# A change to a kernel

A Trainium2 kernel in Tile. Each change is traced through the code before it is run; then its result is given, and at the end why.

## The inputs

From the reference program:

~~~python
D_MODEL = 1024
BATCH = 1
SEQ = 256
DEPTH = 2
HEAD_DIM = 64
MEM_HEADS = 4
MEM_WIDTH = MEM_HEADS * HEAD_DIM
SB_HEADS = (D_MODEL - MEM_WIDTH) // (2 * HEAD_DIM)
MOBA_HEADS = SB_HEADS
SB_WIDTH = SB_HEADS * HEAD_DIM
MOBA_WIDTH = MOBA_HEADS * HEAD_DIM
MIX_WIDTH = SB_WIDTH + MOBA_WIDTH + MEM_WIDTH
IN_COLS = 4 * SB_WIDTH + 4 * MOBA_WIDTH + 2 * MEM_WIDTH
MEM_LEN = 256
SB_BLOCK = 128
MOBA_BLOCK = 256
MOBA_TOPK = 3
MOBA_Q_CHUNK = 64
ROPE_THETA = 500000.0
ROPE_DIMS = HEAD_DIM // 4
NORM_EPS = 1e-6
NEG_INF = -1e30
kernel_name = "hybrid_stickbreak_moba_memxattn"
_drawn_inputs = setup_inputs
def setup_inputs(seed: int = 0) -> dict:
    key = jax.random.key(seed)
    ks = jax.random.split(key, 8)
    x = jax.random.normal(ks[0], (BATCH, SEQ, D_MODEL), jnp.float32)
    mem = jax.random.normal(ks[1], (BATCH, MEM_LEN, D_MODEL), jnp.float32)
    norm_g = 1.0 + 0.02 * jax.random.normal(ks[2], (DEPTH, D_MODEL), jnp.float32)
    w_in = jax.random.normal(ks[3], (DEPTH, D_MODEL, IN_COLS), jnp.float32) * D_MODEL ** -0.5
    mem_norm_g = 1.0 + 0.02 * jax.random.normal(ks[4], (DEPTH, D_MODEL), jnp.float32)
    w_mem_kv = jax.random.normal(ks[5], (DEPTH, D_MODEL, 2 * MEM_WIDTH), jnp.float32) * D_MODEL ** -0.5
    w_out = jax.random.normal(ks[6], (DEPTH, MIX_WIDTH, D_MODEL), jnp.float32) * MIX_WIDTH ** -0.5
    final_norm_g = 1.0 + 0.02 * jax.random.normal(ks[7], (D_MODEL,), jnp.float32)
    return {"x": x, "mem": mem, "norm_g": norm_g, "w_in": w_in, "mem_norm_g": mem_norm_g,
            "w_mem_kv": w_mem_kv, "w_out": w_out, "final_norm_g": final_norm_g}
def setup_inputs(seed=0):
    import zlib
    import numpy as np
    out = dict(_drawn_inputs(seed))
    spreads = {}
    factors = {'norm_g': 5.072, 'mem_norm_g': 8.0, 'final_norm_g': 2.868}
    for name, (base, spread) in spreads.items():
        noise = np.random.default_rng([zlib.crc32(name.encode()), seed]).standard_normal(out[name].shape)
        drawn = base * np.exp(spread * noise) if base else spread * noise
        out[name] = __import__('jax').numpy.asarray(drawn.astype(out[name].dtype))
    for name, factor in factors.items():
        out[name] = (out[name] * factor).astype(out[name].dtype)
    return out
~~~

## The kernel

This version passes the check below.

~~~python
from contextlib import ExitStack
import concourse.bass as bass
import concourse.tile as tile
from concourse import mybir
from concourse._compat import with_exitstack
F32 = mybir.dt.float32
FR = mybir.dt.float32r
BF = mybir.dt.bfloat16
AF = mybir.ActivationFunctionType
OP = mybir.AluOpType
AX = mybir.AxisListType
PSUM = bass.MemoryType.PSUM
DEPTH = 2
D = 1024
KT = 8
SBH = 6
MEMH = 4
EPS = 1e-6
CH = 768
COLS = {"sb_q": (0, 384), "sb_k": (384, 384), "sb_v": (768, 384), "sb_g": (1152, 384),
        "mb_q": (1536, 384), "mb_k": (1920, 384), "mb_v": (2304, 384), "mb_g": (2688, 384),
        "mem_q": (3072, 256), "mem_g": (3328, 256)}
LEAD = 8
RAW = 5
KORD = (0, 1, 2, 6, 7, 3, 4, 5)
LAT_SAME, LAT_CROSS = 130.0, 240.0
P_H0 = -8
P_RX = 1
P_M0 = -4
P_RM = -4
P_M1 = 4
URG = 2
X0_AT = 6
X1_AT = 9
CST_AT = 7
MK_POS = 3
MEM_AT = 1
ORDER = (["sb_q", "sb_k", "sb_v", "mem_q", "mb_q", "mb_k", "mb_v"],) * 2
GATES = (("sb", ((0, 1, 2),)), ("mem", ((0, 1),)), ("mb", ((0, 1), (2,))))
SLACK_PE = 60.0
SLACK = 120.0
def _free(ap):
    n = 1
    for d in ap.shape[1:]:
        n *= d
    return n
class Res:
    def __init__(self, items):
        self.items = [(0.0, None, i) for i in items]
    def best(self):
        return min(self.items, key=lambda r: r[0])
class Task:
    def __init__(self, gen, prio):
        self.gen, self.prio, self.eng, self.req = gen, prio, None, None
        self.t = self.t0 = 0.0
class Sched:
    def __init__(self):
        self.T = {"pe": 0.0, "act": 0.0, "dve": 0.0, "pool": 0.0}
        self.tasks, self.ready, self.res = [], {}, {}
        self.cur = None
    def spawn(self, gen, prio, t=0.0):
        k = Task(gen, prio)
        k.t = k.t0 = t
        self.tasks.append(k)
        self._step(k, None)
    def _step(self, k, val):
        prev, self.cur = self.cur, k
        try:
            k.req = k.gen.send(val)
        except StopIteration:
            self.tasks.remove(k)
        self.cur = prev
    def op(self, eng, cost):
        k = self.cur
        start = max(self.T[eng], k.t0)
        self.T[eng] = start + cost
        k.t, k.eng = start + cost, eng
    def mark(self, name):
        self.ready[name] = self.cur.t + LAT_CROSS
    def free(self, tag, buf):
        self.res[tag].items.append((self.cur.t + LAT_CROSS, None, buf))
    def _avail(self, k, eng):
        r = k.req
        t = k.t
        if k.eng == eng:
            t += 0.0 if eng == "pe" else LAT_SAME
        elif k.eng:
            t += LAT_CROSS
        for n in r.get("need", ()):
            if n not in self.ready:
                return None
            t = max(t, self.ready[n])
        for tag in r.get("alloc", ()):
            items = self.res[tag].items
            if len(items) <= r.get("spare", 0):
                return None
            t = max(t, self.res[tag].best()[0])
        cond = r.get("cond")
        if cond is not None and not cond():
            return None
        return t
    def run(self):
        while self.tasks:
            cands = []
            for k in self.tasks:
                prio = k.prio() if callable(k.prio) else k.prio
                best = None
                for eng, cost in k.req["eng"]:
                    a = self._avail(k, eng)
                    if a is None:
                        continue
                    s = max(a, self.T[eng])
                    if best is None or s + cost < best[0]:
                        best = (s + cost, s, eng)
                if best:
                    cands.append((best[1], prio, best[2], k))
            assert cands, [(k.gen.__name__, k.req) for k in self.tasks]
            s0, _, eng0, _ = min(cands, key=lambda c: (c[0], c[1]))
            slack = SLACK_PE if eng0 == "pe" else SLACK
            _, _, eng, k = min((c for c in cands if c[2] == eng0 and c[0] <= s0 + slack),
                               key=lambda c: (c[1], c[0]))
            t = self._avail(k, eng)
            bufs = []
            for tag in k.req.get("alloc", ()):
                b = self.res[tag].best()
                self.res[tag].items.remove(b)
                bufs.append(b[2])
            k.t0 = t
            self._step(k, (eng, bufs))
@with_exitstack
def hybrid_trunk(ctx: ExitStack, tc: tile.TileContext, x, mem, norm_g, w_in, w_mem_kv, w_out,
                 final_norm_g, xT, memT, gcols, consts, out):
    nc = tc.nc
    cpool = ctx.enter_context(tc.tile_pool(name="const", bufs=1))
    ppool = ctx.enter_context(tc.tile_pool(name="psum", bufs=1, space=PSUM))
    ctx.enter_context(tc.manual_schedule())
    S = Sched()
    nc.scalar.preload_act_table_set("natural_log_exp_and_others")
    def is_psum(ap):
        return ap.tensor.name.startswith("bank")
    def mm(out, lhsT, rhs, start, stop, **kw):
        n = _free(rhs)
        if lhsT.dtype == FR:
            c = max(60.0, n * 0.4167 + 13.0)
        elif lhsT.dtype == BF:
            c = max(28.0, n * 0.44)
        else:
            c = max(110.0, n * 1.667 + 20.0)
        nc.tensor.matmul(out, lhsT=lhsT, rhs=rhs, start=start, stop=stop, **kw)
        S.op("pe", c)
    def tr(out, in_, idt):
        nc.tensor.transpose(out, in_, idt)
        S.op("pe", 109.0)
    def act(out, in_, func=AF.Copy, **kw):
        c = 0.833 * _free(in_) + (50.0 if is_psum(in_) else 93.0)
        for a in ("scale", "bias"):
            if a in kw and not isinstance(kw[a], float):
                c += 93.0
        if "accum_out" in kw:
            c += 93.0
        if func == AF.Copy and not kw:
            nc.scalar.copy(out, in_)
        else:
            nc.scalar.activation(out, in_, func, **kw)
        S.op("act", c)
    def tt(out, a, b, op):
        nc.vector.tensor_tensor(out, a, b, op=op)
        S.op("dve", 1.0417 * _free(out) + 69.0)
    def stt(out, a, s, b, op0, op1):
        nc.vector.scalar_tensor_tensor(out, a, s, b, op0=op0, op1=op1)
        S.op("dve", 1.0417 * _free(out) + (69.0 if isinstance(s, float) else 130.0))
    def ts(out, a, s, op=OP.mult):
        nc.vector.tensor_scalar(out, a, s, None, op0=op)
        S.op("dve", 1.0417 * _free(out) + 65.0)
    def copy(out, in_, eng):
        if eng == "act":
            act(out, in_)
        else:
            nc.vector.tensor_copy(out, in_)
            S.op("dve", _free(in_) * (1.0417 if is_psum(in_) else 0.52) + 65.0)
    def R(*eng, **kw):
        kw["eng"] = [e if isinstance(e, tuple) else (e, 0.0) for e in eng]
        return kw
    def sb(name, shape, dt=F32):
        return cpool.tile(shape, dt, name=name)
    xs = sb("xs", [128, 2, D])
    cst = sb("cst", [128, 512])
    gc = sb("gc", [128, 32])
    identb = sb("identb", [128, 128], BF)
    masks = sb("masks", [128, 2, 128], BF)
    negT = sb("negT", [128, 128])
    negone = sb("negone", [128, 128])
    ones = sb("ones", [128, 128])
    expo = sb("expo", [128, 1])
    junk = sb("junk", [128, 512], BF)
    gb = sb("gb", [128, D])
    uT = sb("uT", [128, KT, 256])
    Ts = [(sb(f"Thi{i}", [128, KT, 256], FR), sb(f"Tlo{i}", [128, KT, 256], FR)) for i in range(2)]
    mxhi = sb("mxhi", [128, KT, 256], FR)
    mxlo = sb("mxlo", [128, KT, 256], FR)
    qs = {n: sb(n + "_q", [128, c, 256]) for n, c in (("sb", 3), ("mem", 2), ("mb", 3))}
    ks = {n: sb(n + "_k", [128, c, 256]) for n, c in (("sb", 3), ("mem", 2), ("mb", 3))}
    vv = {n: sb(n, [128, 2, h, d]) for n, h, d in (("sb_v", 6, 64), ("mb_v", 6, 64), ("mv", 4, 64))}
    gT = sb("gT", [128, KT, 256])
    S.res["ev"] = Res([sb(f"ev{i}", [128, 256]) for i in range(3)])
    raws = [sb(f"raw{i}", [128, CH]) for i in range(RAW)]
    his = [sb(f"hi{i}", [128, CH], FR) for i in range(LEAD)]
    los = [sb(f"lo{i}", [128, CH], FR) for i in range(LEAD)]
    S.res["bank"] = Res([ppool.tile([128, 512], F32, name=f"bank{i}") for i in range(8)])
    S.res["a"] = Res([sb(f"a{i}", [128, 384]) for i in range(3)])
    S.res["w"] = Res([sb(f"w{i}", [128, 512]) for i in range(3)])
    S.res["wT"] = Res([sb(f"wT{i}", [128, 512]) for i in range(5)])
    S.res["ga"] = Res([sb(f"ga{i}", [128, 768]) for i in range(2)])
    S.res["rn"] = Res([(sb(f"rn{i}", [128, 384]), sb(f"ru{i}", [128, 96])) for i in range(2)])
    S.res["st"] = Res([sb(f"st{i}", [128, 4]) for i in range(8)])
    rcx = sb("rcx", [128, 4])
    rcm = sb("rcm", [128, 4])
    rbx = sb("rbx", [128, 256])
    rbm = sb("rbm", [128, 256])
    ss = {(l, t): sb(f"ss{l}{t}", [128, 8]) for l in range(DEPTH + 2) for t in range(2)}
    ident = cst[:, 0:128]
    cosr = cst[:, 128:320].rearrange("p (t h d) -> p t h d", t=2, h=6)
    nsin = cst[:, 320:416].rearrange("p (t h d) -> p t h d", t=2, h=6)
    psin = cst[:, 416:512].rearrange("p (t h d) -> p t h d", t=2, h=6)
    dma_t = {"t": 0.0}
    def dma(dst, src, name=None, q=None, now=0.0):
        (q or nc.sync).dma_start(dst, src)
        n = _free(dst) * 4 * dst.shape[0]
        dma_t["t"] = max(dma_t["t"], now) + n / 340.0
        if name:
            S.ready[name] = dma_t["t"] + 2200.0
    class Piece:
        def __init__(self, name, layer, src, width):
            self.name, self.layer, self.width, self.src = name, layer, width, src
            self.nk = CH // width
            self.kord = KORD if name[:2] == "wo" else tuple(range(KT))
            self.kmap = {}
    order = []
    for l in range(DEPTH):
        wi = w_in[l].rearrange("(k p) c -> p k c", p=128)
        wm = w_mem_kv[l].rearrange("(k p) c -> p k c", p=128)
        wo = w_out[l].rearrange("(k p) c -> p k c", p=128)
        names = ORDER[l] + ["sb_g", "mem_g", "mb_g", "wo0", "wo1", "wo2"]
        i = MK_POS if l == 0 else 0
        names[i:i] = ["mk", "mv"]
        for n in names:
            if n in COLS:
                c, w = COLS[n]
                order.append(Piece(n, l, wi[:, :, c:c + w], w))
            elif n[:2] == "wo":
                c = 384 * int(n[2])
                w = min(384, D - c)
                order.append(Piece(n, l, wo[:, :, c:c + w], w))
            else:
                c = 256 * (n == "mv")
                order.append(Piece(n, l, wm[:, :, c:c + 256], 256))
    pieces = {(p.name, p.layer): p for p in order}
    chunks = []
    for p in order:
        i = 0
        while i < KT:
            kk = [p.kord[i]]
            i += 1
            n = 1 if not chunks or len(chunks) == 1 else p.nk
            while i < KT and len(kk) < n and p.kord[i] == kk[-1] + 1:
                kk.append(p.kord[i])
                i += 1
            for n, k in enumerate(kk):
                p.kmap[k] = (len(chunks), n * p.width)
            chunks.append((p, kk))
    prog = {"dma": 0, "hi": 0, "lo": 0, "done": 0, "cur": 0}
    def dma_chunk(now=0.0):
        j = prog["dma"]
        if j >= len(chunks):
            return
        p, kk = chunks[j]
        n = len(kk)
        dma(raws[j % RAW][:, :n * p.width].rearrange("p (k c) -> p k c", c=p.width),
            p.src[:, kk[0]:kk[0] + n, :], ("raw", j), now=now)
        prog["dma"] += 1
        for t, at in enumerate((X0_AT, X1_AT)):
            if j == at:
                dma(xs[:, t, :], x_r[:, t, :], ("x", t), now=now)
        if j == CST_AT:
            dma(cst, consts[:, 0:512], "cst", now=now)
            dma(S.res["w"].items[0][2][:, :256], consts[:, 512:768], "msk", now=now)
    def hi_task():
        for j, (p, kk) in enumerate(chunks):
            w = len(kk) * p.width
            e, _ = yield R(("act", 0.833 * w), ("dve", 0.52 * w), need=[("raw", j)],
                           cond=lambda: prog["done"] > j - LEAD)
            copy(his[j % LEAD][:, :w], raws[j % RAW][:, :w], e)
            S.mark(("hi", j))
            prog["hi"] = j + 1
    def lo_task():
        for j, (p, kk) in enumerate(chunks):
            w = len(kk) * p.width
            yield R("dve", need=[("hi", j)])
            tt(los[j % LEAD][:, :w], raws[j % RAW][:, :w], his[j % LEAD][:, :w].bitcast(F32), OP.subtract)
            S.mark(("lo", j))
            prog["lo"] = j + 1
            dma_chunk(S.cur.t)
    def urgent(which):
        return lambda: -5 if prog[which] <= prog["cur"] + URG else 60
    x_r = x.rearrange("b (t p) d -> p (b t) d", p=128)
    mem_r = mem.rearrange("b (t p) d -> p (b t) d", p=128)
    xT_r = xT.rearrange("(k p) t -> p k t", p=128)
    memT_r = memT.rearrange("(k p) t -> p k t", p=128)
    out_r = out.rearrange("b (t p) d -> p (b t) d", p=128)
    dma(gc, gcols, "gc", nc.scalar)
    for k0, k1 in ((0, 1), (1, 2), (2, 4), (4, 6), (6, 8)):
        dma(uT[:, k0:k1, :], xT_r[:, k0:k1, :], ("xT", k0))
        if k1 == k0 + 2:
            S.ready["xT", k0 + 1] = S.ready["xT", k0]
        dma_chunk()
    def bcast_row(vec, name):
        nc.gpsimd.dma_start(gb, bass.AP(tensor=vec.tensor, offset=vec.offset, ap=[[0, 128], [1, D]]))
        S.ready[name] = S.cur.t + 4000.0
    def setup():
        yield R("pool")
        nc.gpsimd.memset(ones, 1.0)
        nc.gpsimd.memset(expo, -0.5)
        nc.gpsimd.memset(negone, -1.0)
        S.op("pool", 2400.0)
        S.mark("setup0")
        yield R("pool", need=["cst", "msk"])
        m = S.res["w"].items[0][2][:, :256]
        nc.gpsimd.tensor_copy(identb, ident)
        nc.gpsimd.tensor_copy(masks, m.rearrange("p (m c) -> p m c", m=2))
        nc.gpsimd.tensor_scalar(negT, m[:, 128:256], -1.0, -1.0, op0=OP.is_ge, op1=OP.mult)
        S.op("pool", 2400.0)
        S.mark("setup")
    def nat_k(p, X, t, acc, k, first, last):
        w = p.width
        j, o = p.kmap[k]
        hi, lo = his[j % LEAD], los[j % LEAD]
        a, b = X[0][:, k, t * 128:(t + 1) * 128], X[1][:, k, t * 128:(t + 1) * 128]
        mm(acc, a, hi[:, o:o + w], first, False)
        mm(acc, b, hi[:, o:o + w], False, False)
        mm(acc, a, lo[:, o:o + w], False, last)
    def tr_k(p, X, c, acc, k):
        j, o = p.kmap[k]
        o += c * 128
        hi, lo = his[j % LEAD], los[j % LEAD]
        mm(acc, hi[:, o:o + 128], X[0][:, k, :], k == 0, False)
        mm(acc, hi[:, o:o + 128], X[1][:, k, :], False, False)
        mm(acc, lo[:, o:o + 128], X[0][:, k, :], False, k == KT - 1)
    def wneed(p, k):
        j = p.kmap[k][0]
        prog["cur"] = max(prog["cur"], j)
        return [("hi", j), ("lo", j)]
    def nat_unit(p, X, t, acc, xneed, i0=0, i1=KT):
        for i in range(i0, i1):
            k = p.kord[i]
            yield R("pe", need=wneed(p, k) + xneed(k))
            nat_k(p, X, t, acc, k, i == 0, i == KT - 1)
    def tr_unit(p, X, c, acc, xneed):
        for k in range(KT):
            yield R("pe", need=wneed(p, k) + xneed(k))
            tr_k(p, X, c, acc, k)
    def finish(p):
        prog["done"] = max(prog["done"], max(j for j, _ in p.kmap.values()) + 1)
    def stat_block(src, sst, i):
        act(junk[:, :src.shape[-1]], src, AF.Square, accum_out=sst[:, i:i + 1])
        yield R("dve")
        nc.vector.tensor_scalar(sst[:, 4 + i:5 + i], sst[:, i:i + 1], 1.0 / D,
                                sst[:, 3 + i:4 + i] if i else EPS, op0=OP.mult, op1=OP.add)
        S.op("dve", 75.0)
    def rstd(sst, n, r):
        yield R("pool", need=["setup0"])
        nc.gpsimd.tensor_tensor(r, sst[:, 3 + n:4 + n], expo, op=OP.pow)
        S.op("pool", 620.0)
    def rows_task(l, src, key, name, rc, rb):
        for t in range(2):
            for i in range(2):
                yield R("act", need=[(key, t)])
                m = src(t)
                yield from stat_block(m[:, i * 512:(i + 1) * 512], ss[l, t], i)
            if key == "mem":
                if t == 0:
                    dma(gb, mem_r[:, 1, :], ("mem", 1), now=S.cur.t)
                else:
                    bcast_row(norm_g[1], ("gb", 0))
            yield from rstd(ss[l, t], 2, rc[:, t:t + 1])
            _, (rn,) = yield R("dve", need=["cst"], alloc=["rn"])
            dg = rn[0][:, :128]
            ts(dg, ident, rc[:, t:t + 1])
            _, (pt,) = yield R("pe", alloc=["bank"], need=["setup0"])
            mm(pt[:, :128], ones, dg, True, True)
            S.free("rn", rn)
            yield R("dve")
            copy(rb[:, t * 128:(t + 1) * 128], pt[:, :128], "dve")
            S.free("bank", pt)
        yield R("dve")
        ts(rc[:, 2:4], rc[:, 0:2], 0.125)
        S.mark(name)
    def norm_task(l, t, H, done):
        src = xs[:, t, :]
        r = ss[l, t][:, 7:8]
        yield from rstd(ss[l, t], 3, r)
        for q in range(2):
            s = slice(q * 512, (q + 1) * 512)
            _, (w,) = yield R("dve", need=[("gb", 0)], alloc=["w"])
            stt(w, src[:, s], r, gb[:, s], OP.mult, OP.mult)
            _, (pt,) = yield R("pe", alloc=["bank"])
            for i in range(4):
                tr(pt[:, i * 128:(i + 1) * 128], w[:, i * 128:(i + 1) * 128], ident)
            S.free("w", w)
            pv = pt.rearrange("p (k c) -> p k c", k=4)
            o_hi = H[0][:, q * 4:q * 4 + 4, t * 128:(t + 1) * 128]
            o_lo = H[1][:, q * 4:q * 4 + 4, t * 128:(t + 1) * 128]
            yield R("act")
            act(o_hi, pv)
            yield R("dve")
            tt(o_lo, pv, o_hi.bitcast(F32), OP.subtract)
            S.free("bank", pt)
            S.mark(done + (q,))
        S.mark(done)
    def scale_hi(src, need, col, H, done):
        for k in range(KT):
            yield R("act", need=[need + (k,), "gc"])
            act(H[0][:, k, :], src[:, k, :], AF.Copy, scale=gc[:, col + k:col + k + 1])
            S.mark(done + ("hi", k))
    def scale_lo(src, need, col, H, done):
        for k in range(KT):
            yield R("dve", need=[done + ("hi", k)])
            stt(H[1][:, k, :], src[:, k, :], gc[:, col + k:col + k + 1], H[0][:, k, :].bitcast(F32),
                OP.mult, OP.subtract)
            S.mark(done + (k,))
    def scale_task(src, need, col, H, done, prio):
        S.spawn(scale_hi(src, need, col, H, done), prio, S.cur.t)
        S.spawn(scale_lo(src, need, col, H, done), prio, S.cur.t)
    def load_memT(l):
        for q in range(4):
            dma(uT[:, q * 2:q * 2 + 2, :], memT_r[:, q * 2:q * 2 + 2, :], ("memT", l, 2 * q), now=S.cur.t)
            S.ready["memT", l, 2 * q + 1] = S.ready["memT", l, 2 * q]
    wTs, scs = {}, {}
    HCOL = {"sb": 0, "mb": 384, "mem": 768}
    VN = {"sb": "sb_v", "mb": "mb_v", "mem": "mv"}
    def move(out, src, scale=1.0):
        fast = 0.52 if not is_psum(src) else 1.04
        e, _ = yield R(("act", 0.833 * _free(src)), ("dve", fast * _free(src)))
        if e == "act":
            if isinstance(scale, float) and scale == 1.0:
                act(out, src)
            else:
                act(out, src, AF.Copy, scale=scale)
        elif isinstance(scale, float) and scale == 1.0:
            copy(out, src, "dve")
        else:
            ts(out, src, scale)
    def pair_scores(l, kind, c):
        qn, kn = {"sb": ("sb_q", "sb_k"), "mem": ("mem_q", "mk"), "mb": ("mb_q", "mb_k")}[kind]
        _, sc = yield R("pe", need=["setup", (qn, l, c), (kn, l, c)], alloc=["bank", "bank"], spare=3)
        if kind == "mem":
            regs = [(slice(0, 256), slice(0, 128), slice(0, 256)), (slice(256, 512), slice(128, 256), slice(0, 256))]
        elif kind == "sb":
            regs = [(slice(0, 256), slice(0, 128), slice(0, 256)), (slice(256, 384), slice(128, 256), slice(128, 256))]
        else:
            regs = [(slice(0, 128), slice(0, 128), slice(0, 128)), (slice(128, 384), slice(128, 256), slice(0, 256))]
        st, mv_ = (ks[kind], qs[kind]) if kind == "sb" else (qs[kind], ks[kind])
        for j, (o, a, b) in enumerate(regs):
            for h in range(2):
                r = slice(h * 64, h * 64 + 64)
                mm(sc[h][:, o], st[r, c, a], mv_[r, c, b], j == 0, kind == "mem" and j == 1)
        if kind != "mem":
            for h in range(2):
                for j, o in enumerate((slice(0, 128), slice(256, 384))):
                    if kind == "sb":
                        mm(sc[h][:, o], masks[:, 0, :], identb, False, j == 1)
                    else:
                        mm(sc[h][:, o], identb, masks[:, 1, :], False, j == 1)
        for h in range(2):
            S.mark(("qkdone", l, kind, 2 * c + h))
            scs[l, kind, 2 * c + h] = sc[h]
    def sb_head(l, h):
        _, (a,) = yield R("act", alloc=["a"], need=[("qkdone", l, "sb", h)])
        zb = scs.pop((l, "sb", h))
        z = zb[:, :384]
        act(a, z, AF.Abs)
        yield R("act")
        act(a, a, AF.Exp, scale=-1.0)
        yield R("act")
        act(a, a, AF.Ln, bias=1.0)
        yield R("dve")
        stt(a, z, 0.0, a, OP.max, OP.add)
        yield R("pe")
        mm(z[:, 0:256], negT, a[:, 0:256], False, False, skip_group_check=True)
        mm(z[:, 128:256], negone, a[:, 256:384], False, False, skip_group_check=True)
        mm(z[:, 256:384], negT, a[:, 256:384], False, True, skip_group_check=True)
        S.free("a", a)
        _, (wT,) = yield R("act", alloc=["wT"])
        act(wT[:, :384], z, AF.Exp)
        S.free("bank", zb)
        S.ready["wT", l, "sb", h] = S.cur.t + LAT_CROSS
        wTs[l, "sb", h] = wT
    def soft_head(l, h, kind):
        mb = kind == "mb"
        reg = [(0, 128), (128, 384)] if mb else [(0, 256), (256, 512)]
        _, (st,) = yield R("dve", alloc=["st"], need=[("qkdone", l, kind, h)])
        sc = scs.pop((l, kind, h))
        for t, (r0, r1) in enumerate(reg):
            nc.vector.tensor_reduce(st[:, t:t + 1], sc[:, r0:r1], axis=AX.X, op=OP.max, negate=True)
            S.op("dve", 1.0417 * (r1 - r0) + 65.0)
            if t == 0:
                yield R("dve")
        _, (w,) = yield R("act", alloc=["w"])
        for t, (r0, r1) in enumerate(reg):
            act(w[:, r0:r1], sc[:, r0:r1], AF.Exp, bias=st[:, t:t + 1], accum_out=st[:, 2 + t:3 + t])
        S.free("bank", sc)
        yield R("dve")
        nc.vector.reciprocal(st[:, 0:2], st[:, 2:4])
        S.op("dve", 81.0)
        yield R("dve")
        for t, (r0, r1) in enumerate(reg):
            ts(w[:, r0:r1], w[:, r0:r1], st[:, t:t + 1])
        S.free("st", st)
        n = 3 if mb else 4
        _, (pt,) = yield R("pe", alloc=["bank"], spare=1)
        for i in range(n):
            j = i if n == 3 else (i % 2) * 2 + i // 2
            tr(pt[:, j * 128:(j + 1) * 128], w[:, i * 128:(i + 1) * 128], ident)
        S.free("w", w)
        e, (wT,) = yield R(("act", 0.833 * n * 128), ("dve", 1.04 * n * 128), alloc=["wT"])
        copy(wT[:, :n * 128], pt[:, :n * 128], e)
        S.free("bank", pt)
        S.ready["wT", l, kind, h] = S.cur.t + LAT_CROSS
        wTs[l, kind, h] = wT
    def pair_task(l, kind, c):
        vn = VN[kind]
        V = vv[vn]
        k = HCOL[kind] // 128 + c
        _, (o,) = yield R("pe", alloc=["bank"], spare=1,
                          need=[("wT", l, kind, 2 * c), ("wT", l, kind, 2 * c + 1), (vn, l)])
        w2 = [wTs.pop((l, kind, 2 * c + b)) for b in range(2)]
        for j in range(2):
            q0 = 0 if j == 0 or kind == "mem" else 128
            for b in range(2):
                mm(o[b * 64:b * 64 + 64, q0:256], V[:, j, 2 * c + b, :], w2[b][:, 256 * j:256 * j + 256 - q0],
                   j == 0, j == 1)
        for wT in w2:
            S.free("wT", wT)
        S.mark(("pv", l, kind, c))
        _, (m,) = yield R("dve", need=[("g", l, k)], alloc=["ev"])
        tt(m, o[:, :256], gT[:, k, :], OP.mult)
        S.free("bank", o)
        S.mark(("gm", l, k))
        e, _ = yield R(("act", 306.0), ("dve", 200.0))
        copy(mxhi[:, k, :], m, e)
        yield R("dve")
        tt(mxlo[:, k, :], m, mxhi[:, k, :].bitcast(F32), OP.subtract)
        S.free("ev", m)
        S.mark(("mx", l, k))
    def gate_evac(l, kind, c, acc, group):
        k = HCOL[kind] // 128 + c
        need = [("gm", l - 1, k)] if l else ["rx"]
        if l:
            e, _ = yield R(("act", 213.0), ("dve", 266.0), need=need)
            copy(gT[:, k, :], acc[:, :256], e)
        else:
            yield R("dve", need=need)
            tt(gT[:, k, :], acc[:, :256], rbx, OP.mult)
        S.free("bank", acc)
        S.mark(("ge", l, k))
        if c == group[-1]:
            S.spawn(gate_task(l, HCOL[kind] // 128 + group[0], len(group)), 2, S.cur.t)
    def gate_task(l, k, n):
        g = gT[:, k:k + n, :].rearrange("p k c -> p (k c)")
        _, (a,) = yield R("act", alloc=["ga"], need=[("ge", l, k + i) for i in range(n)])
        a0, a = a, a[:, :n * 256]
        act(a, g, AF.Abs)
        yield R("act")
        act(a, a, AF.Exp, scale=-1.0)
        yield R("act")
        act(a, a, AF.Ln, bias=1.0)
        yield R("dve")
        stt(a, g, 0.0, a, OP.min, OP.subtract)
        yield R("act")
        act(a, a, AF.Exp)
        yield R("dve")
        tt(g, g, a, OP.mult)
        S.free("ga", a0)
        for i in range(n):
            S.mark(("g", l, k + i))
    def rope_task(l, name, t, acc, scale):
        _, (rn,) = yield R("act", alloc=["rn"], need=["cst"])
        n, u = rn
        act(n, acc[:, :384], AF.Copy, scale=scale)
        S.free("bank", acc)
        n3 = n.rearrange("p (h d) -> p h d", h=6)
        u3 = u.rearrange("p (h d) -> p h d", h=6)
        for o, a, b, op in ((u3[:, :, 0:8], n3[:, :, 8:16], nsin[:, t], OP.mult),
                            (u3[:, :, 8:16], n3[:, :, 0:8], psin[:, t], OP.mult),
                            (n3[:, :, 0:16], n3[:, :, 0:16], cosr[:, t], OP.mult),
                            (n3[:, :, 0:16], n3[:, :, 0:16], u3, OP.add)):
            yield R("dve")
            tt(o, a, b, op)
        _, (pt,) = yield R("pe", alloc=["bank"], spare=1)
        for i in range(3):
            tr(pt[:, i * 128:(i + 1) * 128], n[:, i * 128:(i + 1) * 128], ident)
        S.free("rn", rn)
        A = (qs if name == "mb_q" else ks)["mb"]
        if l:
            yield R("act", "dve", need=[("qkdone", l - 1, "mb", h) for h in range(6)])
        yield from move(A[:, :, t * 128:(t + 1) * 128], pt[:, :384].rearrange("p (k c) -> p k c", k=3))
        S.free("bank", pt)
        S.mark((name, l, "t", t))
        if (name, l, "t", 1 - t) in S.ready:
            for c in range(3):
                S.mark((name, l, c))
    def evac_T(l, name, c, acc, scale, rb, rneed):
        kind = {"sb_q": "sb", "sb_k": "sb", "mem_q": "mem", "mk": "mem"}[name]
        need = [("qkdone", l - 1, kind, h) for h in (2 * c, 2 * c + 1)] if l else []
        dst = (qs if name in ("sb_q", "mem_q") else ks)[kind][:, c, :]
        src = acc[:, :256]
        if rb is not None:
            yield R("dve", need=need + [rneed])
            stt(dst, src, scale, rb, OP.mult, OP.mult)
        else:
            yield R("act", "dve", need=need)
            yield from move(dst, src, scale)
        S.free("bank", acc)
        S.mark((name, l, c))
    def evac_v(l, name, t, acc, r, nh, rneed):
        kind = {"sb_v": "sb", "mb_v": "mb", "mv": "mem"}[name]
        need = [("pv", l - 1, kind, c) for c in range(nh // 2)] if l else []
        yield R("act", "dve", need=need + ([rneed] if r is not None else []))
        yield from move(vv[name][:, t, :, 0:64], acc[:, :nh * 64].rearrange("p (h d) -> p h d", h=nh),
                        1.0 if r is None else r)
        S.free("bank", acc)
        S.mark((name, l, "t", t))
        if (name, l, "t", 1 - t) in S.ready:
            S.mark((name, l))
    def resid_task(l, i, t, acc, w, H):
        xb = xs[:, t, i * 384:i * 384 + w]
        yield R("dve")
        tt(xb, acc[:, :w], xb, OP.add)
        S.free("bank", acc)
        yield R("act")
        yield from stat_block(xb, ss[l, t], i)
        S.mark(("res", l, i, t))
        if i == 2 and l == 0:
            S.spawn(norm_task(l, t, H, ("h", 1, t)), 1, S.cur.t)
        elif i == 2:
            S.spawn(out_task(t), 0, S.cur.t)
    def gain_task(i, t, w):
        xb = slice(i * 384, i * 384 + w)
        yield R("dve", need=[("gb", 1), ("res", 1, i, t)])
        tt(xs[:, t, xb], xs[:, t, xb], gb[:, xb], OP.mult)
        S.mark(("gain", i, t))
    def out_task(t):
        r = ss[1, t][:, 7:8]
        yield from rstd(ss[1, t], 3, r)
        for j, (s, q) in enumerate(((slice(0, 512), nc.sync), (slice(512, D), nc.sync))):
            yield R("act" if j == 0 else "dve", need=[("gain", i, t) for i in range(j, 2 + j)])
            if j == 0:
                act(xs[:, t, s], xs[:, t, s], AF.Copy, scale=r)
            else:
                ts(xs[:, t, s], xs[:, t, s], r)
            q.dma_start(out_r[:, t, s], xs[:, t, s])
    def main():
        hT, mT = Ts
        yield R("dve")
        nc.vector.memset(junk, 0.0)
        S.op("dve", 150.0)
        _, (acc,) = yield R("pe", alloc=["bank"])
        for _ in range(10):
            mm(acc, junk[:, :128], junk, True, True)
        S.free("bank", acc)
        scale_task(uT, ("xT",), 0, hT, ("h", 0), P_H0)
        S.spawn(rows_task(2, lambda t: xs[:, t, :], "x", "rx", rcx, rbx), P_RX)
        def mem_loads():
            load_memT(0)
            dma(gb, mem_r[:, 0, :], ("mem", 0), now=S.cur.t)
            scale_task(uT, ("memT", 0), 16, mT, ("mT", 0), P_M0)
            S.spawn(rows_task(3, lambda t: gb, "mem", "rm", rcm, rbm), P_RM)
        for l in range(DEPTH):
            rb = rbx if l == 0 else None
            if l == 0:
                def hneed(k):
                    return [("h", 0, k)]
            else:
                def hneed(k):
                    return [("h", 1, 0, k // 4), ("h", 1, 1, k // 4)]
            def mneed(k):
                return [("mT", l, k)]
            def bank():
                _, (acc,) = yield R("pe", alloc=["bank"], spare=0 if "rm" in S.ready else 1)
                return acc
            def T_piece(n, X, nchunk, need, post):
                p = pieces[n, l]
                for c in range(nchunk):
                    acc = yield from bank()
                    yield from tr_unit(p, X, c, acc[:, :256], need)
                    S.spawn(post(c, acc), 2, S.cur.t)
                finish(p)
            def N_piece(n, X, need, post):
                p = pieces[n, l]
                for t in range(2):
                    acc = yield from bank()
                    yield from nat_unit(p, X, t, acc[:, :p.width], need)
                    S.spawn(post(t, acc), 2, S.cur.t)
                finish(p)
            def mem_kv():
                yield from T_piece("mk", mT, 2, mneed,
                                   lambda c, acc: evac_T(l, "mk", c, acc, 1.0, rbm, "rm"))
                yield from N_piece("mv", mT, mneed,
                                   lambda t, acc: evac_v(l, "mv", t, acc, rcm[:, t:t + 1], 4, "rm"))
            def rr_(t, q=False):
                if l == 0:
                    return rcx[:, 2 * q + t:2 * q + t + 1]
                return None
            for h in range(SBH):
                S.spawn(sb_head(l, h), 10 + h)
            for h in range(MEMH):
                S.spawn(soft_head(l, h, "mem"), 20 + h)
            for h in range(SBH):
                S.spawn(soft_head(l, h, "mb"), 30 + h)
            for p0, kind, n in ((8, "sb", 3), (18, "mem", 2), (28, "mb", 3)):
                for c in range(n):
                    S.spawn(pair_scores(l, kind, c), p0 + 2)
                    S.spawn(pair_task(l, kind, c), p0)
            if l == 1:
                yield from mem_kv()
            if l == 0:
                p = pieces["sb_q", 0]
                accs = []
                for c in range(3):
                    accs.append((yield from bank()))
                for k in range(KT):
                    for c in range(3):
                        yield R("pe", need=wneed(p, k) + hneed(k))
                        tr_k(p, hT, c, accs[c][:, :256], k)
                for c in range(3):
                    S.spawn(evac_T(0, "sb_q", c, accs[c], 0.125, rbx, "rx"), 2, S.cur.t)
                finish(p)
            else:
                yield from T_piece("sb_q", hT, 3, hneed,
                                   lambda c, acc: evac_T(l, "sb_q", c, acc, 0.125, rb, "rx"))
            for i, p in enumerate(ORDER[l]):
                if l == 0:
                    if i == MEM_AT:
                        mem_loads()
                    if i == MK_POS:
                        yield from mem_kv()
                if p == "sb_k":
                    yield from T_piece(p, hT, 3, hneed, lambda c, acc: evac_T(l, "sb_k", c, acc, 1.0, rb, "rx"))
                elif p in ("sb_v", "mb_v"):
                    yield from N_piece(p, hT, hneed, lambda t, acc: evac_v(l, p, t, acc, rr_(t), 6, "rx"))
                elif p == "mem_q":
                    yield from T_piece(p, hT, 2, hneed,
                                       lambda c, acc: evac_T(l, "mem_q", c, acc, 0.125, rb, "rx"))
                elif p == "mb_q":
                    yield from N_piece(p, hT, hneed, lambda t, acc: rope_task(
                        l, "mb_q", t, acc, rr_(t, True) if l == 0 else 0.125))
                elif p == "mb_k":
                    yield from N_piece(p, hT, hneed, lambda t, acc: rope_task(
                        l, "mb_k", t, acc, rr_(t) if l == 0 else 1.0))
            for kind, groups in GATES:
                yield from T_piece(kind + "_g", hT, sum(map(len, groups)), hneed,
                                   lambda c, acc: gate_evac(l, kind, c, acc, [g for g in groups if c in g][0]))
            def xneed(k):
                return [("mx", l, k)]
            X = (mxhi, mxlo)
            hN, mN = mT, hT
            for i, n in enumerate(("wo0", "wo1", "wo2")):
                p = pieces[n, l]
                w = p.width
                accs = [None, None]
                if i == 0:
                    for t in range(2):
                        accs[t] = yield from bank()
                        yield from nat_unit(p, X, t, accs[t][:, :w], xneed, 0, 5)
                for t in range(2):
                    if i == 0:
                        yield from nat_unit(p, X, t, accs[t][:, :w], xneed, 5, 8)
                        if t == 0 and l == 0:
                            load_memT(1)
                            scale_task(uT, ("memT", 1), 24, mN, ("mT", 1), P_M1)
                    else:
                        accs[t] = yield from bank()
                        yield from nat_unit(p, X, t, accs[t][:, :w], xneed)
                    S.spawn(resid_task(l, i, t, accs[t], w, hN), 0, S.cur.t)
                    if l == 1:
                        S.spawn(gain_task(i, t, w), 3 if i == 2 else 70, S.cur.t)
                finish(p)
            if l == 0:
                def late_gb():
                    yield R("pool", need=[("h", 1, 0), ("h", 1, 1)])
                    bcast_row(final_norm_g, ("gb", 1))
                    S.op("pool", 1040.0)
                S.spawn(late_gb(), 50)
            hT, mT = hN, mN
    S.spawn(setup(), 0)
    S.spawn(hi_task(), urgent("hi"))
    S.spawn(lo_task(), urgent("lo"))
    S.spawn(main(), 100)
    S.run()
_INS = ["x", "mem", "norm_g", "w_in", "w_mem_kv", "w_out", "final_norm_g"]
def _constants():
    import numpy as np
    c = np.zeros((128, 768), np.float32)
    i = np.arange(128)
    c[:, 0:128] = np.eye(128)
    inv = np.float32(500000.0) ** (-np.arange(8, dtype=np.float32) * np.float32(2.0) / np.float32(16))
    for t in range(2):
        pos = (t * 128 + i).astype(np.float32)
        ang = (pos[:, None] * inv[None, :].astype(np.float32)).astype(np.float32).astype(np.float64)
        cos, sin = np.cos(ang), np.sin(ang)
        c[:, 128 + t * 96:128 + (t + 1) * 96] = np.tile(np.concatenate([cos, cos], 1), (1, 6))
        c[:, 320 + t * 48:320 + (t + 1) * 48] = np.tile(-sin, (1, 6))
        c[:, 416 + t * 48:416 + (t + 1) * 48] = np.tile(sin, (1, 6))
    c[:, 512:640] = np.where(i[None, :] >= i[:, None], np.float32(-1e30), np.float32(0))
    c[:, 640:768] = np.where(i[None, :] > i[:, None], np.float32(-1e30), np.float32(0))
    return c
def kernel(**inputs):
    import numpy as np
    import concourse.bacc as bacc
    from concourse.bass_utils import run_bass_kernel_spmd
    nc = bacc.Bacc("TRN2", target_bir_lowering=False, num_devices=1)
    arrays, args = {}, []
    for name in _INS:
        arrays[f"in_{name}_dram"] = np.ascontiguousarray(inputs[name])
    arrays["xT_dram"] = np.ascontiguousarray(np.asarray(inputs["x"])[0].T)
    arrays["memT_dram"] = np.ascontiguousarray(np.asarray(inputs["mem"])[0].T)
    g = np.concatenate([np.asarray(inputs["norm_g"]), np.asarray(inputs["mem_norm_g"])])
    arrays["gcols_dram"] = np.ascontiguousarray(g.reshape(32, 128).T)
    arrays["const_dram"] = _constants()
    for name, a in arrays.items():
        args.append(nc.dram_tensor(name, a.shape, mybir.dt.from_np(a.dtype), kind="ExternalInput").ap())
    o = nc.dram_tensor("out_dram", (1, 256, 1024), F32, kind="ExternalOutput").ap()
    with tile.TileContext(nc) as tc:
        hybrid_trunk(tc, *args, o)
    r = run_bass_kernel_spmd(nc, [arrays], core_ids=[0])
    return r.results[0]["out_dram"]
~~~

## The check

Each version is built for the chip and then run in the instruction-level simulator with its race detector on. The run must end, and the outputs must be finite and agree with the reference within bounds. A version can fail by a data race, a semaphore race, a deadlock, NaN or inf, wrong values, a read of memory that it has not written, or a refusal by the build. The simulator fills memory that was never written with NaN and refuses most reads of bytes that still belong to an earlier tile. Tile gives a tile its slot at its first write; tiles of one tag take their slots in the order in which the code first writes them, while other ready work may be reordered; a deadlock over slots is found when the kernel is built.

## Change 1, to the kernel above

~~~diff
--- before.py
+++ after.py
@@ -138,19 +138,26 @@
     nc.scalar.preload_act_table_set("natural_log_exp_and_others")
     def is_psum(ap):
         return ap.tensor.name.startswith("bank")
+    mode = {"m": None}
+    def pe_mode(m):
+        c = 0.0 if mode["m"] == m else 90.0
+        mode["m"] = m
+        return c
     def mm(out, lhsT, rhs, start, stop, **kw):
         n = _free(rhs)
+        half = lhsT.shape[0] == 64 or out.shape[0] == 64
         if lhsT.dtype == FR:
             c = max(60.0, n * 0.4167 + 13.0)
         elif lhsT.dtype == BF:
             c = max(28.0, n * 0.44)
         else:
-            c = max(110.0, n * 1.667 + 20.0)
+            c = max(110.0, n * 1.667 + 10.0)
         nc.tensor.matmul(out, lhsT=lhsT, rhs=rhs, start=start, stop=stop, **kw)
-        S.op("pe", c)
+        m = (lhsT.dtype == FR, lhsT.shape[0], out.shape[0])
+        S.op("pe", (0.5 * c if half else c) + pe_mode(m))
     def tr(out, in_, idt):
         nc.tensor.transpose(out, in_, idt)
-        S.op("pe", 109.0)
+        S.op("pe", 109.0 + pe_mode("t"))
     def act(out, in_, func=AF.Copy, **kw):
         c = 0.833 * _free(in_) + (50.0 if is_psum(in_) else 93.0)
         for a in ("scale", "bias"):
@@ -188,9 +195,8 @@
     gc = sb("gc", [128, 32])
     identb = sb("identb", [128, 128], BF)
     masks = sb("masks", [128, 2, 128], BF)
-    negT = sb("negT", [128, 128])
-    negone = sb("negone", [128, 128])
-    ones = sb("ones", [128, 128])
+    negT = sb("negT", [128, 128], FR)
+    negone = sb("negone", [128, 128], FR)
     expo = sb("expo", [128, 1])
     junk = sb("junk", [128, 512], BF)
     gb = sb("gb", [128, D])
@@ -198,8 +204,9 @@
     Ts = [(sb(f"Thi{i}", [128, KT, 256], FR), sb(f"Tlo{i}", [128, KT, 256], FR)) for i in range(2)]
     mxhi = sb("mxhi", [128, KT, 256], FR)
     mxlo = sb("mxlo", [128, KT, 256], FR)
-    qs = {n: sb(n + "_q", [128, c, 256]) for n, c in (("sb", 3), ("mem", 2), ("mb", 3))}
-    ks = {n: sb(n + "_k", [128, c, 256]) for n, c in (("sb", 3), ("mem", 2), ("mb", 3))}
+    qs = {n: sb(n + "_q", [128, c, 256]) for n, c in (("sb", 3), ("mem", 2))}
+    ks = {n: sb(n + "_k", [128, c, 256]) for n, c in (("sb", 3), ("mem", 2))}
+    qs["mb"], ks["mb"] = uT[:, 0:3, :], uT[:, 3:6, :]
     vv = {n: sb(n, [128, 2, h, d]) for n, h, d in (("sb_v", 6, 64), ("mb_v", 6, 64), ("mv", 4, 64))}
     gT = sb("gT", [128, KT, 256])
     S.res["ev"] = Res([sb(f"ev{i}", [128, 256]) for i in range(3)])
@@ -208,7 +215,8 @@
     los = [sb(f"lo{i}", [128, CH], FR) for i in range(LEAD)]
     S.res["bank"] = Res([ppool.tile([128, 512], F32, name=f"bank{i}") for i in range(8)])
     S.res["a"] = Res([sb(f"a{i}", [128, 384]) for i in range(3)])
-    S.res["w"] = Res([sb(f"w{i}", [128, 512]) for i in range(3)])
+    S.res["w"] = Res([sb(f"w{i}", [128, 512]) for i in range(4)])
+    S.res["ah"] = Res([(sb(f"ah{i}", [128, 384], FR), sb(f"al{i}", [128, 384], FR)) for i in range(2)])
     S.res["wT"] = Res([sb(f"wT{i}", [128, 512]) for i in range(5)])
     S.res["ga"] = Res([sb(f"ga{i}", [128, 768]) for i in range(2)])
     S.res["rn"] = Res([(sb(f"rn{i}", [128, 384]), sb(f"ru{i}", [128, 96])) for i in range(2)])
@@ -318,9 +326,8 @@
         S.ready[name] = S.cur.t + 4000.0
     def setup():
         yield R("pool")
-        nc.gpsimd.memset(ones, 1.0)
         nc.gpsimd.memset(expo, -0.5)
-        nc.gpsimd.memset(negone, -1.0)
+        nc.gpsimd.memset(negone.bitcast(F32), -1.0)
         S.op("pool", 2400.0)
         S.mark("setup0")
         yield R("pool", need=["cst", "msk"])
@@ -384,9 +391,10 @@
             yield from rstd(ss[l, t], 2, rc[:, t:t + 1])
             _, (rn,) = yield R("dve", need=["cst"], alloc=["rn"])
             dg = rn[0][:, :128]
-            ts(dg, ident, rc[:, t:t + 1])
+            nc.vector.tensor_scalar(dg, ident, rc[:, t:t + 1], -1.0, op0=OP.mult, op1=OP.mult)
+            S.op("dve", 200.0)
             _, (pt,) = yield R("pe", alloc=["bank"], need=["setup0"])
-            mm(pt[:, :128], ones, dg, True, True)
+            mm(pt[:, :128], negone.bitcast(F32), dg, True, True)
             S.free("rn", rn)
             yield R("dve")
             copy(rb[:, t * 128:(t + 1) * 128], pt[:, :128], "dve")
@@ -434,7 +442,8 @@
         for q in range(4):
             dma(uT[:, q * 2:q * 2 + 2, :], memT_r[:, q * 2:q * 2 + 2, :], ("memT", l, 2 * q), now=S.cur.t)
             S.ready["memT", l, 2 * q + 1] = S.ready["memT", l, 2 * q]
-    wTs, scs = {}, {}
+    wTs, scs, sps, ws = {}, {}, {}, {}
+    turn = {"sb": 0, "w": 0}
     HCOL = {"sb": 0, "mb": 384, "mem": 768}
     VN = {"sb": "sb_v", "mb": "mb_v", "mem": "mv"}
     def move(out, src, scale=1.0):
@@ -464,12 +473,12 @@
                 r = slice(h * 64, h * 64 + 64)
                 mm(sc[h][:, o], st[r, c, a], mv_[r, c, b], j == 0, kind == "mem" and j == 1)
         if kind != "mem":
-            for h in range(2):
-                for j, o in enumerate((slice(0, 128), slice(256, 384))):
-                    if kind == "sb":
-                        mm(sc[h][:, o], masks[:, 0, :], identb, False, j == 1)
-                    else:
-                        mm(sc[h][:, o], identb, masks[:, 1, :], False, j == 1)
+            ma, mb_ = (masks[:, 0, :], identb) if kind == "sb" else (identb, masks[:, 1, :])
+            for j, o in enumerate((slice(0, 128), slice(256, 384))):
+                for i in range(2):
+                    for h in range(2):
+                        r = slice((h ^ i) * 64, (h ^ i) * 64 + 64)
+                        mm(sc[h][:, o], ma[r, :], mb_[r, :], False, j == 1 and i == 1)
         for h in range(2):
             S.mark(("qkdone", l, kind, 2 * c + h))
             scs[l, kind, 2 * c + h] = sc[h]
@@ -484,16 +493,31 @@
         act(a, a, AF.Ln, bias=1.0)
         yield R("dve")
         stt(a, z, 0.0, a, OP.max, OP.add)
-        yield R("pe")
-        mm(z[:, 0:256], negT, a[:, 0:256], False, False, skip_group_check=True)
-        mm(z[:, 128:256], negone, a[:, 256:384], False, False, skip_group_check=True)
-        mm(z[:, 256:384], negT, a[:, 256:384], False, True, skip_group_check=True)
+        e, (hl,) = yield R(("act", 320.0), ("dve", 200.0), alloc=["ah"], cond=lambda: 3 * l + h // 2 <= turn["sb"])
+        copy(hl[0], a, e)
+        yield R("dve")
+        tt(hl[1], a, hl[0].bitcast(F32), OP.subtract)
         S.free("a", a)
+        S.mark(("sp", l, h))
+        sps[l, h] = (z, hl)
+        yield R("act", need=[("sums", l, h // 2)])
         _, (wT,) = yield R("act", alloc=["wT"])
         act(wT[:, :384], z, AF.Exp)
         S.free("bank", zb)
         S.ready["wT", l, "sb", h] = S.cur.t + LAT_CROSS
         wTs[l, "sb", h] = wT
+    def pair_sums(l, c):
+        yield R("pe", need=[("sp", l, 2 * c), ("sp", l, 2 * c + 1)])
+        zs = [sps.pop((l, 2 * c + b)) for b in range(2)]
+        for z, hl in zs:
+            for x in hl:
+                mm(z[:, 0:384], negT, x, False, False, skip_group_check=True)
+        for z, hl in zs:
+            for i, x in enumerate(hl):
+                mm(z[:, 128:256], negone, x[:, 256:384], False, i == 1, skip_group_check=True)
+            S.free("ah", hl)
+        turn["sb"] += 1
+        S.mark(("sums", l, c))
     def soft_head(l, h, kind):
         mb = kind == "mb"
         reg = [(0, 128), (128, 384)] if mb else [(0, 256), (256, 512)]
@@ -504,7 +528,7 @@
             S.op("dve", 1.0417 * (r1 - r0) + 65.0)
             if t == 0:
                 yield R("dve")
-        _, (w,) = yield R("act", alloc=["w"])
+        _, (w,) = yield R("act", alloc=["w"], cond=lambda: 5 * l + (2 if mb else 0) + h // 2 <= turn["w"] + 1)
         for t, (r0, r1) in enumerate(reg):
             act(w[:, r0:r1], sc[:, r0:r1], AF.Exp, bias=st[:, t:t + 1], accum_out=st[:, 2 + t:3 + t])
         S.free("bank", sc)
@@ -515,12 +539,22 @@
         for t, (r0, r1) in enumerate(reg):
             ts(w[:, r0:r1], w[:, r0:r1], st[:, t:t + 1])
         S.free("st", st)
-        n = 3 if mb else 4
-        _, (pt,) = yield R("pe", alloc=["bank"], spare=1)
-        for i in range(n):
-            j = i if n == 3 else (i % 2) * 2 + i // 2
-            tr(pt[:, j * 128:(j + 1) * 128], w[:, i * 128:(i + 1) * 128], ident)
-        S.free("w", w)
+        S.mark(("w", l, kind, h))
+        ws[l, kind, h] = w
+    def pair_turn(l, kind, c):
+        n = 3 if kind == "mb" else 4
+        hs = (2 * c, 2 * c + 1)
+        _, pts = yield R("pe", alloc=["bank", "bank"], spare=2, need=[("w", l, kind, h) for h in hs])
+        for h, pt in zip(hs, pts):
+            w = ws.pop((l, kind, h))
+            for i in range(n):
+                j = i if n == 3 else (i % 2) * 2 + i // 2
+                tr(pt[:, j * 128:(j + 1) * 128], w[:, i * 128:(i + 1) * 128], ident)
+            S.free("w", w)
+        turn["w"] += 1
+        for h, pt in zip(hs, pts):
+            S.spawn(evac_w(l, kind, h, pt, n), 20 + 10 * (kind == "mb") + h, S.cur.t + LAT_CROSS)
+    def evac_w(l, kind, h, pt, n):
         e, (wT,) = yield R(("act", 0.833 * n * 128), ("dve", 1.04 * n * 128), alloc=["wT"])
         copy(wT[:, :n * 128], pt[:, :n * 128], e)
         S.free("bank", pt)
@@ -600,8 +634,7 @@
             tr(pt[:, i * 128:(i + 1) * 128], n[:, i * 128:(i + 1) * 128], ident)
         S.free("rn", rn)
         A = (qs if name == "mb_q" else ks)["mb"]
-        if l:
-            yield R("act", "dve", need=[("qkdone", l - 1, "mb", h) for h in range(6)])
+        yield R("act", "dve", need=[("mT", l, k) for k in range(KT)])
         yield from move(A[:, :, t * 128:(t + 1) * 128], pt[:, :384].rearrange("p (k c) -> p k c", k=3))
         S.free("bank", pt)
         S.mark((name, l, "t", t))
@@ -719,6 +752,7 @@
             for p0, kind, n in ((8, "sb", 3), (18, "mem", 2), (28, "mb", 3)):
                 for c in range(n):
                     S.spawn(pair_scores(l, kind, c), p0 + 2)
+                    S.spawn(pair_sums(l, c) if kind == "sb" else pair_turn(l, kind, c), p0 + 1)
                     S.spawn(pair_task(l, kind, c), p0)
             if l == 1:
                 yield from mem_kv()
~~~

### Trace

1. Hunks in order.
- `mm`, `tr`: cost model only, which shifts the emission order of `Sched`.
- `negT`, `negone` become FR; `ones` goes.
- `qs["mb"]`, `ks["mb"]` alias `uT[:, 0:3, :]`, `uT[:, 3:6, :]`.
- Resource `w` grows from 3 to 4; new `ah`, two pairs of [128, 384] FR.
- `setup`: `negone` set through an F32 view.
- `rows_task`: `dg` negated, multiplied by `negone` as F32.
- New dicts `sps`, `ws`, counters `turn`.
- `pair_scores`: each K=128 mask matmul becomes two K=64 matmuls into `sc[h]`.
- `sb_head`: hi/lo split into `ah`; sums move to `pair_sums`.
- `soft_head`: `cond` on `w`; transposes move to `pair_turn`, copies to `evac_w`.
- `rope_task`: waits on `("mT", l, k)` instead of `qkdone`.
- `main` spawns the new tasks.

2. SBUF bytes per partition. xs 8192, cst 2048, gc 128, identb 256, masks 512, negT and negone 1024, junk 1024, gb 4096, uT 8192, Ts 32768, mxhi and mxlo 16384, qs and ks 10240, vv 8192, gT 8192, ev 3072, raws 15360, his and los 49152, a 4608, w 8192, ah 6144, wT 10240, ga 6144, rn 3840, rbx and rbm 2048. The sum is 210048. The 19 small tiles at 32 bytes add 608, giving 210656 against about 208 KiB. Net growth is 2048 + 6144 − 6144 − 512 = 1536 bytes. It fits.

3. `rows_task`. `dg` = ident × r × (−1). Then out[m, n] = Σ_k (−1)·dg[k, n] = r[n], the same broadcast as before. `need=["setup0"]` follows the memset, and both operands are F32.

4. FR constants. `negT` takes 0 or −1 from `is_ge` and `mult`; `negone` takes −1.0. Both values have a zero mantissa, so narrowing loses nothing. `negT` is written before `S.mark("setup")`, which `pair_scores` needs, and `pair_sums` comes after that. One question stays open: `negone` is written as `negone.bitcast(F32)` and read as an FR `lhsT` in `pair_sums`, and `negT` is a GpSimd write to FR. Whether the build accepts these, the Trainium skill does not say.

5. The `uT` alias. Can a rope write hit `uT` while memT is still read, or a load hit it while q and k are read? Layer 0: `uT` holds xT, then memT(0). `scale_lo` marks `("mT", 0, k)` after its read, and it needs the `hi` mark of the same k. The move in `rope_task` needs all eight marks, so both reads of every k are emitted first and Tile orders the write behind them. `load_memT(1)` follows `nat_unit(..., 5, 8)`, which covers `KORD[5:8]` = 3, 4, 5 and needs `("mx", 0, 3..5)`. These are the mb chunks (384 // 128 = 3), downstream of all three mb `pair_scores`. Layer 1's rope needs `("mT", 1, k)`, which comes after that load, so the removed `qkdone` wait is implied. Both t halves are written before `(name, l, c)` is marked, so scores never read memT bytes.

6. `pair_sums` arithmetic. The old code applied `negT` to columns 0:256 and 256:384; one matmul over 0:384 is the same, and 384 fp32 columns fit a bank. `negone` still adds block 256:384 into `z[:, 128:256]`. Each term runs for hi and lo, whose sum is `a`. All carry start False, and the `j == 0` score matmul was the only one to clear the bank's bits; columns 0:384 were all written by score matmuls, so they accumulate. The `Exp` waits on `("sums", l, h // 2)`. Values hold.

7. Can `Sched` stall on resources? `ah`: `3 * l + h // 2 <= turn["sb"]` admits pair 0 at turn 0, pair 2 at turn 2, layer 1's last pair at turn 5; one pair needs exactly two entries. `w`: indices 0, 1 (mem), 2, 3, 4 (mb), then 5 to 9. At turn n, indices up to n + 1 are admitted and n pairs are done, so at most two pairs hold four buffers. Banks: `pair_turn` needs three free, while `pair_scores` can leave two. With turn = 2, mb pairs 0 and 1 release four score banks after their `Exp`, so the turn proceeds. A stall would need three waiting score pairs while the mem pairs are unturned; `mem_q` precedes `mb_q` and `mb_k` in `ORDER`, which makes that unlikely, not impossible.

8. Mask matmuls, arithmetic. Σ over k in 0:64 plus Σ over k in 64:128 of ma[k, m]·mb_[k, n] equals the old K=128 product. For h = 0, i = 0, 1 gives r = 0:64, 64:128; for h = 1 it gives 64:128, 0:64. Each bank gets both halves, and both operands start at the same partition.

9. Mask matmuls, PSUM access. The line is `mm(sc[h][:, o], ma[r, :], mb_[r, :], False, j == 1 and i == 1)`. The output spans 128 partitions, so all four quadrants. The TensorE stream for j = 0, columns 0:128:
- i=0, h=0: rows 0:64 → `sc[0]`
- i=0, h=1: rows 64:128 → `sc[1]`
- i=1, h=0: rows 64:128 → `sc[0]`
- i=1, h=1: rows 0:64 → `sc[1]`

Then j = 1 starts with rows 0:64 → `sc[0]` again. Every instruction here, and the score matmuls before them, has K = 64 and M = 128, so they share one tiling mode. Bank `sc[0]` now receives writes from the row tile at 0 and the row tile at 64, on the same columns. In the passing version each bank saw a single 64-row tile (`r = slice(h * 64, h * 64 + 64)`) followed by full-array matmuls.

10. Does anything order the first and third instruction? The Trainium skill, "TensorE: Matmul & The Clock Gate", states that matmuls start and end in program order, but that matmuls in different row groups run concurrently, a few nanoseconds apart. Ending in order does not keep their writes from overlapping. The Trainium skill, "PSUM — Partial Sum Buffer", states that different row tiles may not access one bank at the same time, that software must synchronise them, and that such writes in one tiling mode raise a collision. The second instruction occupies rows 64:128 but writes the other bank and carries no wait on the first. The loop has no `yield`, and a `yield` would only steer emission order. Tile gives two TensorE writes queue order alone. No semaphore lies between row tile 0 and row tile 64 on `sc[0]`, nor on `sc[1]`. This is a bank conflict.

11. `pair_turn` and `evac_w`. The transposes are full-array, each head has its own bank, `ws.pop` follows the `("w", l, kind, h)` mark, and the column order `j` is unchanged. `evac_w` frees `pt` after its copy. The `msk` staging in `w0` is consumed by `setup` before any head allocates `w`.

12. Weighing. Space, the alias and the arithmetic close. The FR producers of step 4 and the bank stall of step 7 are possible failures at build time, with no printed line that makes them certain. The conflict of steps 9 and 10 is emitted on every schedule, first in `pair_scores(0, "sb", c)`, early in layer 0. The version is expected to build and then fail on the unordered TensorE writes from two row tiles into one PSUM bank.

Verdict before the run: it fails with a data race (chance of passing: 24 in 100).

### Result

The version failed with a data race.

~~~text
PsumBankConflict: PSUM bank conflict (core 0): PE WRITE(bank0_113) and the earlier PE WRITE(bank0_113) both use PSUM bank 0, partitions 0-31, and nothing orders them: the earlier instruction is PE instruction #212 and engine PE is only synchronized with PE instructions through #190. PSUM collision: two Tensor Engine matmuls from different row tiles (stationary operands at SBUF partitions 0 and 64, tiling mode 64x128) write the same PSUM bank quadrant (partitions 0-127 and 0-127) without ordering. The PE array runs different row tiles of one tiling mode concurrently; on trn2 this is NRT error 1004 (PSUM_COLLISION) at 4 or more fp32 columns per matmul and silently wrong sums at 1-2 columns.
Prior Instruction I-497 :  PE Matmult out=[dt.float32@bank0_113_set:[[512, 128], [1, 128]]] in=[dt.bfloat16@identb_67_set:[[128, 64], [1, 128]], dt.bfloat16@masks_68_set:[[256, 64], [1, 128]]] start_tensor_calc=False stop_tensor_calc=False tile_size=(64, 128) tile_position=(0, 0) ldweights=False 
Current Instruction I-499 :  PE Matmult out=[dt.float32@bank0_113_set:[[512, 128], [1, 128]]] in=[dt.bfloat16@identb_67_set+8192:[[128, 64], [1, 128]], dt.bfloat16@masks_68_set+16384:[[256, 64], [1, 128]]] start_tensor_calc=False stop_tensor_calc=False tile_size=(64, 128) tile_position=(64, 0) ldweights=False 
~~~

## Trying a fix

Steps 9 and 10 found this. I-497 is the mask matmul at `tile_position=(0, 0)` and I-499 the one at (64, 0), both into `bank0_113`, PE #212 being unordered. Whole 128-row operands leave each bank one mask tile, without a new wait.

~~~diff
--- before.py
+++ after.py
@@ -476,8 +476,6 @@
             ma, mb_ = (masks[:, 0, :], identb) if kind == "sb" else (identb, masks[:, 1, :])
             for j, o in enumerate((slice(0, 128), slice(256, 384))):
-                for i in range(2):
-                    for h in range(2):
-                        r = slice((h ^ i) * 64, (h ^ i) * 64 + 64)
-                        mm(sc[h][:, o], ma[r, :], mb_[r, :], False, j == 1 and i == 1)
+                for h in range(2):
+                    mm(sc[h][:, o], ma, mb_, False, j == 1)
         for h in range(2):
             S.mark(("qkdone", l, kind, 2 * c + h))
~~~

Each score bank again gets one 64-row tile's scores and then full-array mask matmuls, the combination that passed before. The mask product, start flags and final stop are kept, and no SBUF or PSUM is added. Modelled costs shift slightly, so `Sched` may take another order around `turn` and the spare banks. Later code was hidden by this early stop: the `uT` alias, the FR constants and `pair_sums`. Their traced order and values hold, so a pass is likely. Chance of passing: 82 in 100.

The patched version passed the check.

The pass confirms the cause and the cure: full-array mask matmuls leave no second 64-row tile on a score bank, and no wait is added. The patch gives up the pairing of 64-row mask matmuls and keeps `j` outermost with the heads alternating. The printed code shows no other place to mend. The run tested the other hunks only together, and the patched version was not run on a chip.

## Why change 1 failed

The rule that decides the case is in the message and in the Trainium skill, "PSUM — Partial Sum Buffer": different row tiles of one tiling mode must not write one bank quadrant at the same time, and software must synchronise them. Before the change, each score bank met a single 64-row tile, fixed by `h`, and then full-array matmuls. The fault is one that trn2 itself would meet: message and skill agree on error 1004 at 4 or more fp32 columns, and these write 128.

The trace in hindsight. Steps 9 and 10 decided it, and step 12 names the right branch: the reported pair reads plane 0 of `masks`, which only the sb branch of `pair_scores` does. The sums of step 2 recount: 210048, 608, 210656, growth 1536. The patched version keeps the FR `negT` and `negone`, the `uT` alias and `pair_turn`, so the doubts of steps 4 and 7 close for the build and simulator, not for the chip.

To carry over. When a K=128 matmul is split into 64-row halves that accumulate into one output, list the row tile and PSUM bank of each instruction in issue order. Writes from two row tiles of one tiling mode into one bank quadrant need synchronisation between them, such as a semaphore, or must be avoided, for example by a separate bank for each row tile or, as here, by a full-array matmul; interleaving with writes to another bank does not order them.
